# A change to a kernel

A Trainium2 kernel in Tile. Each change is traced through the code before it is run; then its result is given, and at the end why.

## The inputs

From the reference program:

~~~python
D_MODEL = 2048
BATCH = 1
SEQ = 512
DEPTH = 1
N_META = 16
CONV_W = D_MODEL // 2
N_CONV_GROUPS = 16
CONV_K = 3
RWKV_W = D_MODEL // 2
HEAD_N = 64
N_RWKV_HEADS = RWKV_W // HEAD_N
DECAY_LORA = 96
AAA_LORA = 96
GATE_LORA = 256
D_FF = 5632
FFN_K = 3
RMS_EPS = 1e-6
GN_EPS = 64e-5
DECAY_SCALE = math.exp(-0.5)
CONV_COLS = 3 * CONV_W
RWKV_COLS = 3 * RWKV_W + DECAY_LORA + AAA_LORA + GATE_LORA
IN_COLS = CONV_COLS + RWKV_COLS
kernel_name = "hymba_conv_rwkv7_hybrid_layer"
_drawn_inputs = setup_inputs
def setup_inputs(seed: int = 0) -> dict:
    key = jax.random.key(seed)
    ks = jax.random.split(key, 24)
    f32 = jnp.float32
    nrm = lambda k, shape, s: jax.random.normal(k, shape, f32) * s
    d = D_MODEL
    return {
        "x": nrm(ks[0], (BATCH, SEQ, d), 1.0),
        "meta_tokens": nrm(ks[1], (N_META, d), 1.0),
        "g_pre_mix": 1.0 + nrm(ks[2], (d,), 0.05),
        "w_in": nrm(ks[3], (d, IN_COLS), d ** -0.5),
        "conv_w": nrm(ks[4], (CONV_K, CONV_W), CONV_K ** -0.5),
        "mu_rwkv": jax.random.uniform(ks[5], (RWKV_COLS,), f32, 0.1, 0.9),
        "w_decay_up": nrm(ks[6], (DECAY_LORA, RWKV_W), 0.1 * DECAY_LORA ** -0.5),
        "w0": nrm(ks[7], (RWKV_W,), 0.5) - 0.5,
        "a_up": nrm(ks[8], (AAA_LORA, RWKV_W), 0.1 * AAA_LORA ** -0.5),
        "a0": nrm(ks[9], (RWKV_W,), 0.1),
        "g_up": nrm(ks[10], (GATE_LORA, RWKV_W), GATE_LORA ** -0.5),
        "k_k": 0.85 + nrm(ks[11], (RWKV_W,), 0.05),
        "k_a": 1.0 + nrm(ks[12], (RWKV_W,), 0.05),
        "r_k": nrm(ks[13], (N_RWKV_HEADS, HEAD_N), 0.1),
        "ln_x_w": 1.0 + nrm(ks[14], (RWKV_W,), 0.05),
        "ln_x_b": nrm(ks[15], (RWKV_W,), 0.02),
        "w_out": nrm(ks[16], (CONV_W + RWKV_W, d), (CONV_W + RWKV_W) ** -0.5),
        "g_post_mix": 1.0 + nrm(ks[17], (d,), 0.05),
        "g_pre_ffn": 1.0 + nrm(ks[18], (d,), 0.05),
        "w_gate_up": nrm(ks[19], (d, 2 * D_FF), d ** -0.5),
        "conv_ffn": nrm(ks[20], (FFN_K, D_FF), FFN_K ** -0.5),
        "w_down": nrm(ks[21], (D_FF, d), D_FF ** -0.5),
        "g_post_ffn": 1.0 + nrm(ks[22], (d,), 0.05),
    }
def setup_inputs(seed=0):
    import zlib
    import numpy as np
    out = dict(_drawn_inputs(seed))
    spreads = {}
    factors = {'w_decay_up': 8.0,
     'a_up': 3.415,
     'a0': 2.672,
     'k_k': 8.0,
     'ln_x_w': 3.116,
     'ln_x_b': 7.673}
    for name, (base, spread) in spreads.items():
        noise = np.random.default_rng([zlib.crc32(name.encode()), seed]).standard_normal(out[name].shape)
        drawn = base * np.exp(spread * noise) if base else spread * noise
        out[name] = __import__('jax').numpy.asarray(drawn.astype(out[name].dtype))
    for name, factor in factors.items():
        out[name] = (out[name] * factor).astype(out[name].dtype)
    return out
~~~

## The kernel

This version passes the check below. Parts that the changes do not touch are left out, as marked.

~~~python
import heapq
import math
from contextlib import ExitStack, contextmanager
import numpy as np
import concourse.bass as bass
import concourse.tile as tile
from concourse import mybir
F32 = mybir.dt.float32
F32R = mybir.dt.float32r
AF = mybir.ActivationFunctionType
ALU = mybir.AluOpType
AX = mybir.AxisListType
PSUM = bass.MemoryType.PSUM
DRAM = bass.MemoryType.DRAM
D = 2048
SEQ = 512
META = 16
L = SEQ + META
KT = D // 128
# ... lines 20 to 24 left out
T0 = META - 2
TY = L - T0
FF = 5632
NF = FF // 128
GF = 4
NG = NF // GF
# ... lines 31 to 43 left out
HW = 258
HA = 264
# ... lines 46 to 48 left out
LD, L1, L2, PO, FC = 4.5, 3.2, 3.0, 7.0, 0.68
I1, I2, I3, I4, I5, MD = 2.0, 3.5, 4.0, (29.0, 34.0, 34.0, 34.0), 5.0, 0.75
LAG, LATE = 7, 6
PARTS = 3
N1, N2 = 9, 5
LAST = (2, 3), (0,), (1,)
TURN = np.arange(D).reshape(4, KT, 32).transpose(1, 0, 2).reshape(-1)
J4 = 6
# ... lines 57 to 63 stand in the diff
DGE = 2048
TRIES = 8
LAND, GAP = 1.2, {"PE": 0.3, "DVE": 0, "ACT": 0, "POOL": 0, "SP": 0}
RANK = dict.fromkeys(("scan", "load", "inv", "ahead", "last", "prep", "lora", "norm", "lorain", "rkv", "conv"), 2)
class Tile:
    def __init__(self, pool, shape, dtype, kw):
        self.pool, self.shape, self.dtype, self.kw = pool, shape, dtype, kw
        self.key = (pool, kw.get("tag", kw.get("name")))
        self.bufs = kw.get("bufs", pool.bufs)
        self.real = None
        self.uses = []
        if pool.space == "dram":
            self.ids = np.arange(shape[0])
        else:
            g = -(-shape[0] // 32)
            self.ids = np.arange(g * int(np.prod(shape[1:]))).reshape([g] + list(shape[1:]))
        self.size = self.ids.size
    def get(self):
        if self.real is None:
            self.real = self.pool.real.tile(self.shape, self.dtype, **self.kw)
        return self.real
class View:
# ... lines 86 to 88 left out
    def shape(self):
# ... lines 90 to 92 left out
    def __getitem__(self, key):
# ... lines 94 to 98 left out
        else:
            a, b, _ = k[0].indices(parts)
            parts, ids = b - a, ids[(slice(a // 32, -(-b // 32)),) + k[1:]]
        return self.then("__getitem__", (key,), {}, parts, ids)
    def rearrange(self, pattern, **kw):
        if self.tile.pool.space == "dram":
            return self.then("rearrange", (pattern,), kw, self.parts, self.ids)
        sides = []
        for side in pattern.split("->"):
            out, group = [], None
            for w in side.replace("(", " ( ").replace(")", " ) ").split():
                if w == "(":
                    group = []
                elif w == ")":
                    out.append(group)
                    group = None
                elif group is None:
                    out.append([w])
                else:
                    group.append(w)
            sides.append(out)
        size = {}
        for n, group in zip(self.ids.shape, sides[0]):
            known = 1
            for w in group:
                if w in kw:
                    size[w] = kw[w]
                    known *= kw[w]
            for w in group:
                if w not in size:
                    size[w] = n // known
        names = [w for g in sides[0] for w in g]
        ids = self.ids.reshape([size[w] for w in names])
        ids = ids.transpose([names.index(w) for g in sides[1] for w in g])
        ids = ids.reshape([int(np.prod([size[w] for w in g])) for g in sides[1]])
        return self.then("rearrange", (pattern,), kw, self.parts, ids)
# ... lines 135 to 139 left out
    def bitcast(self, dtype):
        return self.then("bitcast", (dtype,), {}, self.parts, self.ids)
    def get(self):
        x = self.tile.get()
        for name, args, kw in self.ops:
            x = getattr(x, name)(*args, **kw)
        return x
# ... lines 147 to 153 left out
    def __init__(self, plan, real, bufs, space="sbuf"):
        self.plan, self.real, self.bufs, self.space = plan, real, bufs, space
    def tile(self, shape, dtype, **kw):
        t = Tile(self, shape, dtype, kw)
        return View(t, (), shape[0], t.ids)
class Engine:
    def __init__(self, plan, name, real):
        self.plan, self.name, self.real = plan, name, real
# ... lines 162 to 168 left out
class Plan:
    def __init__(self, tc):
        self.tc, self.on, self.kept, self.stage, self.rank, self.pe_rank = tc, False, [], 0, 2, 2
# ... lines 172 to 174 left out
    def step(self, rank, pe=None):
        old = self.rank, self.pe_rank
        self.stage += 1
        self.rank, self.pe_rank = rank, rank if pe is None else pe
        yield
        self.rank, self.pe_rank = old
# ... lines 181 to 198 left out
    def slots(self):
        rings, seen = {}, {}
        for x in self.kept:
            for a in [x["out"]] + x["also"] + x["ins"]:
                if isinstance(a, View) and a.tile not in seen and a.tile.pool.space != "dram":
# ... lines 204 to 208 left out
                    old = min(ring, key=lambda t: t.uses[-1][0])
# ... lines 210 to 252 left out
        return tuple(next(i for i in (32, 64, 128) if i >= n) for n in (w.parts, int(np.prod(w.shape[1:]))))
    def two(self, x):
        e = x["engine"].name
        if e == "POOL":
            return x["op"] == "tensor_tensor"
        big = [a for a in x["ins"] if len(a.shape) > 1 and int(np.prod(a.ids.shape)) > 64]
        return e == "DVE" and len(big) > 1 and all(a.tile.pool.space == "sbuf" for a in big)
# ... lines 260 to 267 left out
    def order(self):
        self.slots()
        units, of, last = [], {}, None
# ... lines 271 to 280 left out
        self.units, self.after = units, [[] for _ in units]
        self.before = [{of[j] for x in xs for j in x["deps"]} - {u} for u, xs in enumerate(units)]
# ... lines 283 to 288 left out
        first = self.paths()
        best = None
        for _ in range(TRIES):
# ... lines 292 to 295 left out
            first = self.back(ends)
# ... lines 297 to 301 left out
    def paths(self):
# ... lines 303 to 312 left out
        at = [0.0] * n
# ... lines 314 to 318 left out
    def back(self, ends):
        left, ready = [len(a) for a in self.after], [0.0] * len(self.units)
        wait, go, free = {e: [] for e in HOP}, {e: [] for e in HOP}, dict.fromkeys(HOP, 0.0)
# ... lines 322 to 324 left out
        at = [0.0] * len(self.units)
        for _ in at:
            t, e = min((free[e] if go[e] else max(free[e], wait[e][0][0]), i, e) for i, e in enumerate(HOP)
                       if go[e] or wait[e])[::2]
# ... lines 329 to 340 left out
    def run(self, rank):
        units, cost = self.units, self.cost
        left, ready = [len(b) for b in self.before], [0.0] * len(units)
        wait, go = {e: [] for e in HOP}, {e: [] for e in HOP}
# ... lines 345 to 352 left out
        for _ in units:
            t, e = min((free[e] if go[e] else max(free[e], wait[e][0][0]), i, e) for i, e in enumerate(HOP)
                       if go[e] or wait[e])[::2]
# ... lines 356 to 361 left out
            if e in ("DVE", "POOL") and self.two(x):
                end, two = busy["POOL" if e == "DVE" else "DVE"]
                if two and end > t:
                    aside = [u]
# ... lines 366 to 401 left out
        self.on = False
# ... lines 403 to 410 left out
def hymba(tc, I, out, ysp=None):
    nc = tc.nc
    plan = Plan(tc)
    V, S, G, PE, SP = (Engine(plan, n, e) for n, e in (("DVE", nc.vector), ("ACT", nc.scalar), ("POOL", nc.gpsimd),
                                                       ("PE", nc.tensor), ("SP", nc.sync)))
    ctx = ExitStack()
    def pool(ctx, name, bufs, kind="sbuf"):
        kw = {} if kind == "sbuf" else {"space": PSUM if kind == "psum" else DRAM}
        return Pool(plan, ctx.enter_context(tc.tile_pool(name=name, bufs=bufs, **kw)), bufs, kind)
    cp, ap, wp = pool(ctx, "cp", 1), pool(ctx, "ap", 1), pool(ctx, "wp", 2)
    mp, dp = pool(ctx, "mp", 2, "psum"), pool(ctx, "dp", 1, "dram")
    plan.on = True
# ... lines 423 to 425 left out
    z0 = cp.tile([128, 1], F32, name="z0")
    V.memset(z0, 0.0)
    S.activation(out=z0, in_=z0, func=AF.Copy, scale=1.0)
    def pc(n, i):
        c = COLS[n] + i
        return par[0][:, c:c + 1] if c < NMIX else par[1][:, c - NMIX:c - NMIX + 1]
# ... lines 432 to 434 left out
    def wload(src, into=None):
        raw = wp.tile([128, 2 * HW], F32, name="raw", bufs=3)[:, :512]
        hi, lo = into or (wp.tile([128, 512], F32R, name="whi", bufs=3), wp.tile([128, 512], F32R, name="wlo", bufs=3))
# ... lines 438 to 442 left out
    def gemm(src, mov, spans, first=None, into=None, kept=None, parts=1):
# ... lines 444 to 458 left out
    def run(g):
        for _ in g:
            pass
# ... lines 462 to 470 left out
    def split(x, hi, lo, scale=None):
        if scale is None:
            S.copy(hi, x)
            V.tensor_tensor(out=lo, in0=x, in1=hi.bitcast(F32), op=ALU.subtract)
        else:
            S.activation(out=hi, in_=x, func=AF.Copy, scale=scale)
            V.scalar_tensor_tensor(out=lo, in0=x, scalar=scale, in1=hi.bitcast(F32), op0=ALU.mult, op1=ALU.subtract)
# ... lines 478 to 482 left out
        S.activation(out=r, in_=m, func=AF.Abs_reciprocal_sqrt)
        S.activation(out=q, in_=r, func=AF.Square)
        V.tensor_tensor(out=q, in0=m, in1=q, op=ALU.mult)
    def rms(ss, r, m, q, psp, tag, pb=2, eps=None, o=None):
        n = r.shape[-1]
        ps = psp.tile([128, 512], F32, name="psn", tag=tag, bufs=pb)[:, :n]
# ... lines 489 to 503 left out
    with ExitStack() as ctx1:
# ... lines 505 to 764 left out
        CH = ((0, 9), (9, NC))
        def moves(s, i):
            c0, c1 = CH[i]
# ... lines 768 to 785 left out
        def inverses(s, i):
            c0, c1 = CH[i]
# ... lines 788 to 804 left out
        def load(s):
            inverses(s, 0)
            yield 0, SD
        def inverse(s):
# ... lines 809 to 812 left out
            H = C // 2
# ... lines 814 to 820 left out
            def blocks(x):
                return x.rearrange("q (b e) -> q b e", b=2)[:, :, :H * C].rearrange("q b (s t) -> q b s t", s=H)[:, :, :, :H]
# ... lines 823 to 849 left out
        def scan(s):
# ... lines 851 to 854 left out
            for c in range(NC):
                cur, nxt = SUV[c % 3], SUV[(c + 1) % 3]
                b, c0 = (0, 0) if c < CH[1][0] else (1, CH[1][0])
# ... lines 858 to 1017 left out
        held = None
        while tasks or any(fills) or cur:
# ... lines 1020 to 1022 left out
            go = [t for t in ready if t[4] <= now and (t[1][0] not in ("prep", "norm") or held in (None, t[1]))]
# ... lines 1024 to 1059 left out
        for i, k in enumerate(KORD):
            if k in ylast:
                yr = ylast[k]
            else:
                yr = p1.tile([128, LP], F32, name="rv"[i % 2], bufs=2)[:, :TY]
                SP.dma_start(yr, ysp[k])
            yf.append(a_tiles(i, 2 * HA))
            ys.append([x[:, :TY] for x in yf[i]])
            split(yr, *ys[i])
        plan.give()
# ... lines 1070 to 1076 stand in the diff
        def small(n=258):
            return two()[:, 0, :n]
        def wide(name="raw"):
            if name == "raw":
                return wp.tile([128, 2 * HW], F32, name="raw", bufs=3)
            return p2.tile([128, 2 * HW], F32, name=name, bufs=1)
        def big(tag, dtype=F32R):
            return p2.tile([128, 1024], dtype, name=tag, bufs=WB[tag])
        def rms2(ss, r, o=None):
            n = r.shape[-1]
            m = small(n)
            rms(ss, r, m, small(n), ps2, "d", o=o)
            return m
        def rms1(i):
            o = ps2.tile([128, 512], F32, name="r1p", tag="d", bufs=2)[:, :HY[i][1] - HY[i][0]]
            with plan.step(0):
                rms2([ss[i], sq[i]], r1[i], o)
            r1[i] = o
        def by_half(t):
            return [t[:, i * HW:i * HW + b - a] for i, (a, b) in enumerate(HY)]
        ss, r1 = by_half(wide("hxh")), by_half(wide("hxl"))
        hs = [a_tiles(m, 2 * HA) for m in range(KT)]
        WIN = ((0, 258), (256, TY))
        sq = [None, None]
        def mixed(x, m, i):
            a, b = HY[i]
            sq[i] = ss[i] if m == 0 else small(b - a)
            with plan.step(0 if m >= KT - 2 else 2):
# ... lines 1105 to 1122 stand in the diff
                return [x[:, :258] for x in hs[m]] if i else [b11[:, m, p] for p in range(2)]
            return [x[:, i * HA:i * HA + 258] for x in hs[m]]
        def half(ps, i):
            a, b = HY[i]
            return [(ps[i][:, :b - a], a, b)]
        H = KT // 2
        def block(n):
            t = p2.tile([128, H * 2 * 258 + 32 * (n == 2)], F32R, name=f"tt{n}", bufs=1)
            return t[:, :H * 2 * 258].rearrange("p (a b c) -> p a b c", a=H, b=2)
        def plus(o, x, y):
            V.tensor_tensor(out=o, in0=x, in1=y, op=ALU.add)
        def less(o, x, y):
            V.tensor_tensor(out=o, in0=x, in1=y, op=ALU.subtract)
        def load(src):
            raw = big("R", F32)
            SP.dma_start(raw, src)
            return raw
        def parted(raw, hi=None, lo=None):
            hi, lo = hi or [big("H")], lo or [big("O")]
            n = 1024 // len(hi)
            for i, x in enumerate(hi):
                S.copy(x, raw[:, i * n:i * n + n])
            n = 1024 // len(lo)
            for i, x in enumerate(lo):
                hn = len(hi) * n // 1024
                hp = hi[0][:, i * n:i * n + n] if len(hi) == 1 else hi[i]
                V.tensor_tensor(out=x, in0=raw[:, i * n:i * n + n], in1=hp.bitcast(F32), op=ALU.subtract)
            def at(parts, c, w=128):
                n = 1024 // len(parts)
                return parts[c // n][:, c % n:c % n + w]
            return lambda *c: at(hi, *c), lambda *c: at(lo, *c)
        T2, T3, T4 = (block(n) for n in range(3))
# ... lines 1155 to 1166 left out
        plan.head = HEAD
# ... lines 1168 to 1192 left out
        def product(raw, x, o=None, start=True):
            o = ps2.tile([128, 512], F32, name="u", bufs=2)[:, :258] if o is None else o
            w = parted(raw)
            for p, q in ((0, 0), (0, 1), (1, 0)):
                with plan.step(2, FILL):
                    for j in range(H):
                        PE.matmul(o, w[p](128 * j), x[j][q], start=(start and p == q == j == 0), stop=p == 1 and j == H - 1,
                                  skip_group_check=True)
            return o
        def pair(n):
            a22, a21, a11, a12 = (load(I["w_pair"][n, i]) for i in (3, 2, 0, 1))
            s1 = big("R", F32)
            plus(s1, a21, a22)
            k = two()
            def row(r, i, o, k=None):
                m = MS + 2 * n + r
# ... lines 1209 to 1216 stand in the diff
            row(0, 0, product(a12, Y21), k[:, 0])
            less(a11, s1, a11)
            product(a11, Y2, c, False)
            S.copy(k[:, 1], c)
            less(a21, a22, a11)
            less(a11, a12, a11)
            plus(k[:, 1], product(a11, Y22), k[:, 1])
            product(a21, Y3, c, False)
            S.copy(k[:, 0], c)
            product(a22, Y4, c, False)
            row(1, 0, c)
            o = product(s1, Y1)
            row(0, 1, o, k[:, 1])
            row(1, 1, o, k[:, 0])
        for n in range((KT - 2 - MS) // 2):
# ... lines 1232 to 1250 left out
        for m, (ps, keep) in zip(range(KT - 2, KT), last):
# ... lines 1252 to 1270 left out
        hid = {}
        def chain(f, zg, up, i0=0, i1=2, s=None):
# ... lines 1273 to 1275 left out
            def c0():
                G.tensor_tensor(out=zg[:, n], in0=zg[:, n], in1=rb[:, n], op=ALU.mult)
            def c1():
                if "u" not in s:
                    s["u"] = wide()
                S.activation(out=s["u"][:, w], in_=zg[:, w], func=AF.Copy, scale=pc("conv_ffn", f))
            def c2():
                u = s["u"][:, w]
                for i in (1, 2):
                    V.scalar_tensor_tensor(out=u, in0=zg[:, i + 256 * i0:i + 256 * i1], scalar=pc("conv_ffn", i * NF + f),
                                           in1=u, op0=ALU.mult, op1=ALU.add)
            def c3():
                u = s["u"]
                S.activation(out=u[:, w], in_=u[:, w], func=AF.Silu)
                if isinstance(up, list):
                    for i in range(2):
                        o = u[:, 256 * i:256 * i + 256]
                        V.tensor_tensor(out=o, in0=o, in1=up[i], op=ALU.mult)
# ... lines 1294 to 1305 stand in the diff
            S.copy(zg[:, :256], ps[0][:, :256])
            S.copy(zg[:, 256:TY], ps[1])
            return chain(f, zg, pu)
        def first(f, n):
            t = mp.tile([128, 2, 512], F32, name="mps")
            u = ps2.tile([128, 512], F32, name="u", bufs=2)
            return [t[:, i, :258] for i in range(2)], [u[:, i * 256:i * 256 + 256] for i in range(2)]
# ... lines 1313 to 1316 left out
        ff = [first(0, 0), first(1, 1)]
        w0, w1 = [], []
        for b in range(4):
            def pair(n):
                return [wp.tile([128, 512], F32R, name=n, bufs=3) for _ in range(2)]
            w0.append(parted(load(I["w_gu"][0, b]), None if b < 3 else pair("whi"), None if b < 3 else pair("wlo")))
        for b in range(4):
            if b % 2 == 0:
                t = p2.tile([128, 2, 2, 1024], F32R, name=f"tt{b // 2}", bufs=1)
            w1.append(parted(load(I["w_gu"][1, b]), [t[:, b % 2, 0]], [t[:, b % 2, 1]]))
        def beside():
            yield from residual(1)
            sb = [wide() for _ in range(2)]
# ... lines 1330 to 1355 stand in the diff
                x = normed(two(), j, 0)
                t = normed(wide().rearrange("p (a b) -> p a b", a=2), j, 256)
                less(t, t, x)
                for i in range(2):
                    split(t[:, i], *[y[:, HA:HA + 258] for y in hs[j + i]])
                yield
                u = normed(two(), H + j, 256)
                less(u, u, t)
                split(u, X2[:, j:j + 2, 0], X2[:, j:j + 2, 1])
                yield
                less(x, u, x)
                split(x[:, :, 2:], X3[:, j:j + 2, 0, :256], X3[:, j:j + 2, 1, :256])
                yield
        def last_sum(X2, j, n):
            x = normed(two()[:, :n], H + j, 0)
# ... lines 1371 to 1379 left out
        for i in range(2):
            for f in ((0, 1), (1, 0))[i]:
                for _ in fill(halves2(ff[f], (w0, w1)[f], i)):
# ... lines 1383 to 1386 left out
                    if n % 2 == 0:
                        next(res, None)
        run(res)
        sb, = norms
        for i, (c, d) in enumerate(HY):
            m2 = rms2([x[:, c:d] for x in sb], rb[:, c:d])
            SP.dma_start(msp[2 * i:2 * i + 2].rearrange("(o t) p -> o (t p)", o=1), m2[0:1, 2 - 2 * i:])
        chains = [plain(f, *ff[f]) for f in range(2)]
        T2, T3 = block(0), block(1)
        su = sums(T2, T3)
        tr = turned()
        for f in (2, 3):
            t = mp.tile([128, 2, 512], F32, name="mps")
            ff.append(([t[:, i, :258] for i in range(2)],
                       [ps2.tile([128, 512], F32, name="du"[f - 2], bufs=2)[:, :256] for _ in range(2)]))
            n = 0
            for b in (0, 2, 1, 3):
                w = parted(load(I["w_gu"][f, b]))
                outs = [(ff[f][b // 2][i], i, 2 * (b // 2)) for i in range(2)]
                if f == 3 and b == 1:
                    run(su)
                    su = (last_sum(T2, j, 2) for j in range(0, J4, 2))
                for _ in fill(standard(outs, w, H * (b % 2), x_of, b % 2 == 0, b % 2 == 1)):
                    n += 1
                    if n % 2 == 0:
                        c = next((c for c in chains if c), None)
                        if n % 4 and c:
                            c.pop(0)()
                        else:
                            next(su, None)
                            with plan.step(3):
                                next(tr, None)
            chains.append(plain(f, *ff[f]))
        for c in chains[:3]:
            run(x() for x in c)
# ... lines 1422 to 1428 stand in the diff
        X1 = [[x[:, HA:HA + 258] for x in hs[j]] for j in range(H)]
        X2, X3 = ([[t[:, j, p, :n] for p in range(2)] for j in range(H)] for t, n in ((T2, 258), (T3, 256)))
        X4 = [[x[:, :256] for x in hs[j]] for j in range(H)]
        units = []
# ... lines 1433 to 1456 stand in the diff
                    S.copy(s[n], o)
                return post
            def p3(o):
                s["zg"] = wide()
                plus(s["zg"][:, 256:TY], o, s["u2"])
            def p7(o):
                s["zu"] = wide()
                plus(s["zu"][:, 256:512], o[:, 2:], s["m5"][:, 2:])
            def p2_(o):
                plus(s["zg"][:, :256], o, s["m1"][:, :256])
            def p4(o):
                S.copy(s["zu"][:, :256], o[:, 2:])
            def unit(raw, x, bank, post, go=False):
                u = {}
                def prep():
                    u["w"] = parted(s[raw])
                def pe():
                    if bank is None:
                        o = ps2.tile([128, 512], F32, name="u", bufs=2)[:, :256]
                    else:
                        if not go:
                            s["xy", bank] = mp.tile([128, 2, 512], F32, name="mps")
                        o = s["xy", bank][:, 0, :258]
                    hi, lo = u["w"]
                    y = o[:, 2:] if go and x[0][0].shape[-1] < 258 else o
                    for j in range(H):
                        for q in range(2):
                            PE.matmul(y, hi(128 * j), x[j][q], start=(j == 0 and q == 0 and not go), stop=False,
                                      skip_group_check=True)
                    for j in range(H):
                        PE.matmul(y, lo(128 * j), x[j][0], start=False, stop=j == H - 1, skip_group_check=True)
                    u["o"] = o
                units.append((prep, pe, lambda: post(u["o"])))
            unit("a11", X11, 0, kept("m1"))
# ... lines 1491 to 1497 stand in the diff
            if f < NF - 1:
                def step(i):
# ... lines 1500 to 1507 stand in the diff
                    s["c", i] = chain(f, s["zg"], s["zu"], i, i + 1, two)
                    s["c", i][0]()
                def rest():
                    for i in range(1, 5):
                        s["c", 0][i]()
                at(b + 5, begin, 1)
                at(b + 5, lambda: s["c", 1][1]())
                at(b + 6, begin, 0)
                for i in (2, 3, 4):
                    at(b + 6, lambda i=i: s["c", 1][i]())
                ev["rest"] = rest
        def down_pe(g, t, o, w, ii):
            for i in ii:
                x = hid[g * GF + i]
                for pi, (p, q) in enumerate(((0, 0), (1, 0), (0, 1))):
# ... lines 1523 to 1533 stand in the diff
                k = len(units)
                u = {}
                def get():
                    u["raw"] = load(I["w_down"][g, 2 * n + i])
                at(k - 5, get)
                def prep():
                    u["w"] = parted(u["raw"])
                def pe():
                    if i == 0:
                        b["o"] = [ps2.tile([128, 512], F32, name="dduu"[t], bufs=2) for t in range(SEQ // 128)]
                    for t, o in enumerate(b["o"]):
# ... lines 1545 to 1560 stand in the diff
            at(1 + i, last_sum, T2, j, 1)
        def planned(ks):
            for k in ks:
                with plan.step(2, FILL):
                    if k >= 0:
                        units[k][1]()
                with plan.step(2):
                    if k > 0:
                        units[k - 1][2]()
                    for e in ev.pop(k, []):
# ... lines 1571 to 1577 stand in the diff
                for k in range(K0, len(units) - K1):
                    units[k][1]()
                    units[k - 1][2]()
                    for e in ev.pop(k, []):
                        e()
                    if k + 2 < len(units):
                        units[k + 2][0]()
        plan.on, plan.head = True, HEAD3
        planned(range(len(units) - K1, len(units)))
        with plan.step(1):
            units[-1][2]()
            ev.pop("rest")()
        assert not ev, ev
        wd = []
        def last_w(n):
            if n == len(wd):
                raw = load(I["w_down"][NG - 1, n])
                if n < 2:
                    wd.append(parted(raw))
                else:
                    two = [a_tiles(2 * n - 4 + i, SEQ) for i in range(2)]
                    wd.append(parted(raw, *zip(*two)))
            return wd[n]
        tail = p2.tile([128, 2, D], F32, name="tt0", bufs=1)
        hh, gp = tail[:, 0], tail[:, 1]
        junk = p2.tile([128, 8, 512], F32, name="tt1", bufs=1)
        st = p2.tile([128, 64], F32, name="rb", bufs=1)
        m2 = st[:, :4]
        r3 = {}
        def last_part(i):
            ts = LAST[i]
            def bank(t):
                return ps2.tile([128, 512], F32, name="ud"[t % 2], bufs=2)
            def down_some(t, n, o, ii):
                for f in ii:
                    with plan.step(2, FILL):
                        down_pe(NG - 1, t, o, lambda f: last_w(2 * n + f // 2), (f,))
            early = {(n, t): bank(t) for n in range(0 if i else 2) for t in ts}
            for n, t in early:
                down_some(t, n, early[n, t], range(GF - 1))
            for n in range(D // 512):
                for t in ts:
                    o = early.get((n, t)) or bank(n if len(ts) == 1 else t)
                    down_some(t, n, o, range(GF - 1 if (n, t) in early else 0, GF))
# ... lines 1622 to 1634 stand in the diff
                with plan.step(0):
                    V.tensor_reduce(out=ss, in_=st[:, 4 + 4 * t:8 + 4 * t], axis=AX.X, op=ALU.add)
                    V.scalar_tensor_tensor(out=m, in0=ss, scalar=1.0 / D, in1=m2[:, t:t + 1], op0=ALU.mult, op1=ALU.add)
                    rsqrt_guess(m, r, q)
                    S.activation(out=r, in_=r, func=AF.Copy, scale=-0.5)
                    V.scalar_tensor_tensor(out=o, in0=q, scalar=-3.0, in1=r, op0=ALU.add, op1=ALU.mult)
                r3[t] = o
# ... lines 1642 to 1660 stand in the diff
        SP.dma_start(m2, msp.rearrange("t p -> p t"))
        SP.dma_start(gp, I["gpf"])
        SP.dma_start(hh, out[128:256])
        plan.behind = None
        S.activation(out=m2, in_=m2, func=AF.Copy, scale=EPS)
        for i in range(len(LAST)):
            last_part(i)
            if i + 1 < len(LAST):
                with plan.step(3):
                    for t in LAST[i]:
                        finish(t)
        with plan.step(1):
# ... lines 1673 to 1675 left out
def layout(np, inp):
# ... lines 1677 to 1715 left out
    pi = np.arange(128)[:, None]
# ... lines 1717 to 1724 left out
def kernel(**inputs):
# ... lines 1726 to 1730 left out
    I = {k: nc.dram_tensor(k + "_dram", v.shape, mybir.dt.from_np(v.dtype), kind="ExternalInput").ap()
# ... lines 1732 to 1738 left out
~~~

## The check

Each version is built for the chip and then run in the instruction-level simulator with its race detector on. The run must end, and the outputs must be finite and agree with the reference within bounds. A version can fail by a data race, a semaphore race, a deadlock, NaN or inf, wrong values, a read of memory that it has not written, or a refusal by the build. The simulator fills memory that was never written with NaN and refuses most reads of bytes that still belong to an earlier tile. Tile gives a tile its slot at its first write; tiles of one tag take their slots in the order in which the code first writes them, while other ready work may be reordered; a deadlock over slots is found when the kernel is built.

## Change 1, to the kernel above

~~~diff
--- before.py
+++ after.py
@@ -57,7 +57,7 @@
 K0, K1 = 4, 2
 MS = 6
 MP, JS, HEAD = 2, (0, 0, 3, 3, 2, 0), 8.0
-HEAD3, ENDS = 4.0, (640, 640, 768)
+HEAD3 = 4.0
 HOP = {"PE": 0.6, "DVE": 0.4, "ACT": 0.4, "POOL": 0.4, "SP": 3.0}
 RATE0, RATE = 300e3, 230e3
 FILL = 9
@@ -1070,7 +1070,10 @@
     with ExitStack() as ctx2:
         p2, ps2 = pool(ctx2, "p2", 1), pool(ctx2, "ps2", 1, "psum")
         WB = {"R": 5, "H": 3, "O": 3}
-        h = p2.tile([128, KT, TY], F32, name="acc", bufs=1)
+        h3 = [(m, p2.tile([128, n, TY], F32, name=o, bufs=1)) for m, n, o in ((0, 6, "hb"), (6, 2, "hs"), (8, 8, "acc"))]
+        def h(m, n=0):
+            a, t = next(x for x in reversed(h3) if x[0] <= m)
+            return t[:, m - a:m - a + n] if n else t[:, m - a]
         msp = dp.tile([SEQ // 128, 128], F32, name="msp")
         def two():
             return p2.tile([128, 2, 258], F32, name="q", bufs=3)
@@ -1105,18 +1108,18 @@
                 S.activation(out=sq[i], in_=x, func=AF.Square)
             if 0 < m < KT - 1:
                 G.tensor_tensor(out=ss[i], in0=ss[i], in1=sq[i], op=ALU.add)
-            S.activation(out=h[:, m, a:b], in_=x, func=AF.Copy, scale=pc("g_post", m))
+            S.activation(out=h(m)[:, a:b], in_=x, func=AF.Copy, scale=pc("g_post", m))
         def residual(i):
             a, b = HY[i]
             c, d = WIN[i]
             for m in range(0, KT, 2):
-                x, src = h[:, m:m + 2, a:b], I["xT"][m:m + 2, :, T0 + a:T0 + b]
+                x, src = h(m, 2)[:, :, a:b], I["xT"][m:m + 2, :, T0 + a:T0 + b]
                 V.tensor_tensor(out=x, in0=x, in1=r1[i].unsqueeze(1).to_broadcast([128, 2, b - a]), op=ALU.mult)
                 for n in range(2):
                     G.dma_start(x[:, n], src[n], accum_op=ALU.add)
                 for n in (m, m + 1):
                     with plan.step(1):
-                        split(h[:, n, c:d], *act(n, i), pc("g_ffn", n))
+                        split(h(n)[:, c:d], *act(n, i), pc("g_ffn", n))
                 yield
         def act(m, i):
             if m < KT // 2:
@@ -1209,8 +1212,8 @@
                 a, b = HY[i]
                 o = o[:, 2 * i:]
                 if k is not None:
-                    plus(h[:, m, a:b], o, k[:, 2 * i:])
-                    o = h[:, m, a:b]
+                    plus(h(m)[:, a:b], o, k[:, 2 * i:])
+                    o = h(m)[:, a:b]
                 mixed(o, m, i)
             c = product(a11, Y11, mp.tile([128, 2, 512], F32, name="mps")[:, 0, :258])
             S.copy(k[:, 0], c)
@@ -1294,12 +1297,46 @@
                 else:
                     V.tensor_tensor(out=u[:, w], in0=u[:, w], in1=up[:, w], op=ALU.mult)
             def c4():
-                if f not in hid:
-                    if f % GF < 3:
-                        hid[f] = [wp.tile([128, 512], F32R, name=n, bufs=3) for n in ("whi", "wlo")]
-                    else:
-                        hid[f] = [p2.tile([128, 2 * HW], F32R, name=n, bufs=1)[:, :SEQ] for n in ("hxh", "hxl")]
-                split(s["u"][:, w], *[x[:, w] for x in hid[f]])
+                if f // GF in (0, NG - 1):
+                    if f not in hid:
+                        if f % GF < 3:
+                            hid[f] = [wp.tile([128, 512], F32R, name=n, bufs=3) for n in ("whi", "wlo")]
+                        else:
+                            hid[f] = [p2.tile([128, 2 * HW], F32R, name=n, bufs=1)[:, :SEQ] for n in ("hxh", "hxl")]
+                    split(s["u"][:, w], *[x[:, w] for x in hid[f]])
+                    return
+                i = f % 2
+                old = kept_h[:, i]
+                if f % GF < 2:
+                    S.copy(old, s["u"][:, :512])
+                    return
+                u = s["u"][:, :512]
+                if i:
+                    b = [p2.tile([128, 2 * HW], F32R, name=n, bufs=1)[:, :SEQ] for n in ("hxh", "hxl")]
+                else:
+                    b = [wp.tile([128, 512], F32R, name=n, bufs=3) for n in ("whi", "wlo")]
+                c = [hb[:, 1536 * i + 768 * k:1536 * i + 768 * k + 768] for k in range(2)]
+                split(u, *b)
+                t = wide()[:, :512]
+                less(t[:, :256], u[:, 256:], old[:, 256:])
+                plus(t[:, 256:], t[:, :256], old[:, :256])
+                less(u[:, :256], u[:, :256], t[:, 256:])
+                split(t, *[x[:, :512] for x in c])
+                split(u[:, :256], *[x[:, 512:] for x in c])
+                for n, x, a in (("X21", b, 0), ("X22", b, 256), ("T3", c, 0), ("T2", c, 256), ("T4", c, 512)):
+                    hid[f // GF, n, i] = [y[:, a:a + 256] for y in x]
+            def c5():
+                i = f % 2
+                old = kept_h[:, i]
+                a = [wp.tile([128, 512], F32R, name=n, bufs=3) for n in ("whi", "wlo")]
+                t = wide()[:, :256]
+                less(t, old[:, 256:], old[:, :256])
+                split(old[:, :256], *[x[:, :256] for x in a])
+                split(t, *[x[:, 256:] for x in a])
+                for n, c in (("X11", 0), ("T1", 256)):
+                    hid[f // GF, n, i] = [y[:, c:c + 256] for y in a]
+            if f // GF not in (0, NG - 1) and f % GF < 2:
+                return [c0, c1, c2, c3, c4, c5]
             return [c0, c1, c2, c3, c4]
         def plain(f, ps, pu):
             zg = wide()
@@ -1330,26 +1367,26 @@
             for j in range(H):
                 for n in (2 * j, 2 * j + 1):
                     x = sb[j % 2] if n < 4 and n % 2 == 0 else two().rearrange("p a b -> p (a b)")
-                    S.activation(out=x[:, :TY], in_=h[:, n], func=AF.Square)
+                    S.activation(out=x[:, :TY], in_=h(n), func=AF.Square)
                     if x is not sb[j % 2]:
                         V.tensor_tensor(out=sb[j % 2][:, :TY], in0=sb[j % 2][:, :TY], in1=x[:, :TY], op=ALU.add)
                 yield
             norms.append(sb)
         def turned():
             for m in range(0, KT, 4):
-                for i in range(0, SEQ, 256):
-                    t = big("R", F32)
-                    v = t.rearrange("p (j m c) -> p j m c", j=8, m=4)
+                for i in range(0, SEQ, 128):
+                    t = p2.tile([128, 2 * HW], F32, name=("hxh", "hxl")[i // 128 % 2], bufs=1)[:, :512]
+                    v = t.rearrange("p (j m c) -> p j m c", j=4, m=4)
                     for k in range(4):
-                        V.transpose(v[:, :, k], h[:, m + k, 2 + i:258 + i].rearrange("p (j c) -> p j c", j=8))
+                        V.transpose(v[:, :, k], h(m + k)[:, 2 + i:130 + i].rearrange("p (j c) -> p j c", j=4))
                     for q in range(4):
                         c = 512 * q + 32 * m
-                        SP.dma_start(out[i:i + 256, c:c + 128].rearrange("(j b) c -> b j c", j=8),
-                                     t[32 * q:32 * q + 32].rearrange("p (j c) -> p j c", j=8))
+                        SP.dma_start(out[i:i + 128, c:c + 128].rearrange("(j b) c -> b j c", j=4),
+                                     t[32 * q:32 * q + 32].rearrange("p (j c) -> p j c", j=4))
                     yield
         def normed(o, m, c):
             for i in range(o.shape[1]):
-                S.activation(out=o[:, i], in_=h[:, m + i, c:c + 258], func=AF.Copy, scale=pc("g_ffn", m + i))
+                S.activation(out=o[:, i], in_=h(m + i)[:, c:c + 258], func=AF.Copy, scale=pc("g_ffn", m + i))
             return o
         def sums(X2, X3):
             for j in range(0, H, 2):
@@ -1422,7 +1459,11 @@
         run(su)
         with plan.step(3):
             run(tr)
-        acc = p2.tile([128, SEQ // 128, D], F32, name="acc", bufs=1)
+        acc = p2.tile([128, 2, D], F32, name="acc", bufs=1)
+        hb = p2.tile([128, 3072], F32R, name="hb", bufs=1)
+        kept_h = p2.tile([128, 2, 512], F32, name="hs", bufs=1)
+        accd = dp.tile([2, 128, D], F32, name="accd")
+        acce = dp.tile([2, 128, D // 2], F32, name="acce")
         X11 = [act(j, 0) for j in range(H)]
         X21 = [[x[:, :256] for x in hs[H + j]] for j in range(H)]
         X22 = [[x[:, HA:HA + 258] for x in hs[H + j]] for j in range(H)]
@@ -1433,24 +1474,26 @@
         ev = {}
         def at(k, fn, *a):
             ev.setdefault(k, []).append(lambda: fn(*a))
+        def blocks(b, s, src):
+            def get(n, i):
+                s[n] = load(src(i))
+            def total(o, x, y, op):
+                V.tensor_tensor(out=s[o], in0=s[x], in1=s[y], op=op)
+            def s1():
+                s["s1"] = s["a21"]
+                G.dma_start(s["s1"], src(3), accum_op=ALU.add)
+            at(b - 7, get, "a21", 2)
+            at(b - 5, s1)
+            at(b - 4, get, "a11", 0)
+            at(b - 3, get, "a22", 3)
+            at(b - 2, get, "a12", 1)
+            at(b - 1, total, "a11", "s1", "a11", ALU.subtract)
+            at(b, total, "s1", "a12", "a11", ALU.subtract)
+            at(b + 1, total, "a11", "a22", "a11", ALU.subtract)
         def seven(f):
             b = len(units)
             s = {}
-            def get(n, i):
-                s[n] = load(I["w_gu"][f, i])
-            def total(e, o, x, y, op):
-                e.tensor_tensor(out=s[o], in0=s[x], in1=s[y], op=op)
-            def s1():
-                s["s1"] = big("R", F32)
-                total(V, "s1", "a21", "a22", ALU.add)
-            at(b - 6, get, "a22", 3)
-            at(b - 5, get, "a21", 2)
-            at(b - 4, get, "a11", 0)
-            at(b - 2, s1)
-            at(b - 2, get, "a12", 1)
-            at(b - 1, total, V, "a11", "s1", "a11", ALU.subtract)
-            at(b, total, G, "a21", "a22", "a11", ALU.subtract)
-            at(b, total, V, "s1", "a12", "a11", ALU.subtract)
+            blocks(b, s, lambda i: I["w_gu"][f, i])
             def kept(n):
                 def post(o):
                     s[n] = small()
@@ -1491,7 +1534,7 @@
             unit("s1", X1, 1, kept("m5"))
             unit("a11", X2, 0, kept("u2"), True)
             unit("s1", X22, 1, p3, True)
-            unit("a21", X3, 0, p7, True)
+            unit("a11", X3, 0, p7, True)
             unit("a12", X21, None, p2_)
             unit("a22", X4, 0, p4, True)
             e = len(units)
@@ -1500,8 +1543,10 @@
                     if i == 0:
                         s["chain"] = chain(f, s["zg"], s["zu"])
                     s["chain"][i]()
-                for i in range(5):
-                    at(e - 1 + (i if i < 4 or f % GF else 9), step, i)
+                g = f // GF
+                n = 6 if 0 < g < NG - 1 and f % GF < 2 else 5
+                for i in range(n):
+                    at(e - 1 + (i if i < n - 1 or f % GF else 9 if g == 1 else 11 if n == 6 else 16), step, i)
             else:
                 two = {}
                 def begin(i):
@@ -1523,11 +1568,58 @@
                     PE.matmul(o, x[q][:, 128 * t:128 * t + 128], w(i)[p](512 * (i % 2), 512), start=(i == 0 and pi == 0),
                               stop=(i == GF - 1 and pi == 2))
         def add_up(g, t, n, o):
-            x = acc[:, t, 512 * n:512 * n + 512]
-            if g == 0:
-                S.copy(x, o)
-            else:
-                V.tensor_tensor(out=x, in0=x, in1=o, op=ALU.add)
+            x = total(t, n)
+            V.tensor_tensor(out=x, in0=x, in1=o, op=ALU.add)
+        def total(t, n):
+            if t > 1:
+                return acc[:, t - 2, 512 * n:512 * n + 512]
+            return acc01[0][:, 2048 * (1 - t) + 512 * n:2048 * (1 - t) + 512 * n + 512] if t or n < 2 else acc01[1][:, n - 2]
+        def away(o, to, first):
+            for t in range(2):
+                x = two().rearrange("p a b -> p (a b)")[:, :512] if t else wide()[:, :512]
+                S.copy(x, o[t])
+                if first:
+                    SP.dma_start(to(t), x)
+                else:
+                    G.dma_start(to(t), x, accum_op=ALU.add)
+        def down7(g, e):
+            b = len(units)
+            s = {}
+            blocks(b, s, lambda i: I["w_down"][g, 4 * e + i])
+            def here(h):
+                def post(o):
+                    for t in range(2):
+                        x = acc[:, t, 1024 * e + 512 * h:1024 * e + 512 * h + 512]
+                        V.tensor_tensor(out=x, in0=x, in1=o[t], op=ALU.add)
+                return post
+            def there(h):
+                return lambda o: away(o, lambda t: accd[t, :, 1024 * e + 512 * h:1024 * e + 512 * h + 512], False)
+            def aside(o):
+                away(o, lambda t: acce[t, :, 512 * e:512 * e + 512], g == 1)
+            def unit(raw, x, bank, post, go=False):
+                u = {}
+                def prep():
+                    u["w"] = parted(s[raw])
+                def pe():
+                    if not go:
+                        s["o", bank] = [ps2.tile([128, 512], F32, name="ud"[bank ^ e], bufs=2) for _ in range(2)]
+                    o = s["o", bank]
+                    w = u["w"]
+                    for pi, ps in enumerate((((0, 0), (0, 1)), ((1, 0),))):
+                        for t in range(2):
+                            for i in range(2):
+                                for k, (p, q) in enumerate(ps):
+                                    PE.matmul(o[t], hid[g, x, i][q][:, 128 * t:128 * t + 128], w[p](512 * i, 512),
+                                              start=(not go and pi == i == k == 0), stop=(pi == i == 1),
+                                              skip_group_check=True)
+                units.append((prep, pe, lambda: post(s["o", bank])))
+            unit("a11", "X11", 0, there(0))
+            unit("s1", "T1", 1, here(1))
+            unit("a11", "T2", 0, here(0), True)
+            unit("s1", "X22", 1, here(0), True)
+            unit("a11", "T3", 0, aside, True)
+            unit("a12", "X21", 1, there(0))
+            unit("a22", "T4", 0, there(1), True)
         def down(g, n):
             b = {}
             def part(i):
@@ -1545,16 +1637,33 @@
                         down_pe(g, t, o, lambda _: u["w"], (2 * i, 2 * i + 1))
                 def post():
                     if i:
-                        for t, o in enumerate(b["o"]):
-                            add_up(g, t, n, o)
+                        away(b["o"][:2], lambda t: accd[t, :, 512 * n:512 * n + 512], True)
+                        for t in range(2):
+                            S.copy(acc[:, t, 512 * n:512 * n + 512], b["o"][2 + t])
                 units.append((prep, pe, post))
             for i in range(2):
                 part(i)
+        acc01 = []
+        def reload():
+            acc01.extend([p2.tile([128, 3072], F32, name="hb", bufs=1), p2.tile([128, 2, 512], F32, name="hs", bufs=1)])
+            SP.dma_start(acc01[0][:, :2048], accd[1])
+            SP.dma_start(acc01[0][:, 2048:], accd[0, :, :1024])
+            SP.dma_start(acc01[1].rearrange("p n c -> p (n c)"), accd[0, :, 1024:])
+            for t in range(2):
+                G.dma_start(acc[:, t].rearrange("p (e h c) -> p e h c", e=2, h=2)[:, :, 1],
+                            acce[t].rearrange("p (e c) -> p e c", e=2), accum_op=ALU.add)
         for f in range(4, NF):
             seven(f)
             if f % GF == 0:
-                for n in range(D // 512):
-                    down(f // GF - 1, n)
+                g = f // GF - 1
+                if g:
+                    for e in range(2):
+                        down7(g, e)
+                else:
+                    for n in range(D // 512):
+                        down(g, n)
+                if g == NG - 2:
+                    at(len(units) + 3, reload)
         for i, k in enumerate((0, 1, 2, 3, 4)):
             at(k, chains[3][i])
         for i, j in enumerate(range(J4, H)):
@@ -1571,7 +1680,7 @@
                         e()
                     if 0 <= k + 2 < len(units):
                         units[k + 2][0]()
-        planned(range(-6, K0))
+        planned(range(-7, K0))
         plan.give()
         with tc.manual_schedule(engines={mybir.EngineType.PE}):
             with tc.manual_schedule(engines={mybir.EngineType.DVE, mybir.EngineType.Activation, mybir.EngineType.Pool}):
@@ -1622,13 +1731,13 @@
                     with plan.step(0 if n == 3 else 2):
                         add_up(NG - 1, t, n, o)
                         if i == 0 and n == 1 and t == ts[0]:
-                            V.tensor_scalar(out=z0, in0=acc[:, t, :1], scalar1=0.0, scalar2=1.0, op0=ALU.mult, op1=ALU.add)
+                            V.tensor_scalar(out=z0, in0=acc[:, 0, :1], scalar1=0.0, scalar2=1.0, op0=ALU.mult, op1=ALU.add)
                             S.activation(out=z0, in_=z0, func=AF.Abs_reciprocal_sqrt)
-                        x = acc[:, t, 512 * n:512 * n + 512]
+                        x = total(t, n)
                         S.activation(out=junk[:, 2 * n + t % 2], in_=x, func=AF.Square,
                                      accum_out=st[:, 4 + 4 * t + n:5 + 4 * t + n])
                     with plan.step(3):
-                        (V if n == 3 else G).tensor_tensor(out=x, in0=x, in1=gp[:, 512 * n:512 * n + 512], op=ALU.mult)
+                        (G if i == 0 and n < 3 else V).tensor_tensor(out=x, in0=x, in1=gp[:, 512 * n:512 * n + 512], op=ALU.mult)
             for t in ts:
                 a = st[:, 20 + 8 * t:28 + 8 * t]
                 ss, m, r, q, o = (a[:, k:k + 1] for k in range(5))
@@ -1642,19 +1751,19 @@
         def finish(t):
             to = out[128 * t:128 * t + 128]
             if t != LAST[-1][0]:
-                S.activation(out=acc[:, t], in_=acc[:, t], func=AF.Copy, scale=r3[t])
-                G.dma_start(to, acc[:, t], accum_op=ALU.add)
+                for y, a in ([(acc[:, t - 2], 0)] if t else [(acc01[0][:, 2048:], 0), (acc01[1].rearrange("p n c -> p (n c)"), 1024)]):
+                    S.activation(out=y, in_=y, func=AF.Copy, scale=r3[t])
+                    G.dma_start(to[:, a:a + y.shape[1]], y, accum_op=ALU.add)
                 return
-            a = 0
-            for i, n in enumerate(ENDS):
-                x = acc[:, t, a:a + n]
-                if i < 2:
-                    V.scalar_tensor_tensor(out=x, in0=x, scalar=r3[t], in1=hh[:, a:a + n], op0=ALU.mult, op1=ALU.add)
-                    SP.dma_start(to[:, a:a + n], x)
-                else:
-                    S.activation(out=x, in_=x, func=AF.Copy, scale=r3[t])
-                    G.dma_start(to[:, a:a + n], x, accum_op=ALU.add)
-                a += n
+            x = total(t, 3)
+            S.activation(out=x, in_=x, func=AF.Copy, scale=r3[t])
+            G.tensor_tensor(out=x, in0=x, in1=hh[:, 1536:], op=ALU.add)
+            for n in range(3):
+                x = total(t, n)
+                V.scalar_tensor_tensor(out=x, in0=x, scalar=r3[t], in1=hh[:, 512 * n:512 * n + 512], op0=ALU.mult,
+                                       op1=ALU.add)
+                SP.dma_start(to[:, 512 * n:512 * n + 512], x)
+            SP.dma_start(to[:, 1536:], total(t, 3))
         for n in range(4):
             last_w(n)
         plan.behind = max(x["i"] for x in plan.kept if x["engine"].name == "SP")
~~~

### Trace

1. Hunks in order.
- `ENDS` goes.
- `h` becomes three tiles: tag `hb` (m 0-5), `hs` (m 6-7), `acc` (m 8-15), each `[128, n, 514]` F32, bufs 1. `mixed`, `residual`, `row`, `beside` and `normed` call `h(m)`.
- `c4` and the new `c5` form Winograd operands of the hidden layer in `whi`/`wlo` (3 slots each), `hxh`/`hxl`, `hb`, `kept_h`.
- `turned` stages in `hxh`/`hxl`, 128 tokens at a time.
- `acc` shrinks to `[128, 2, D]`. New are `hb` (F32R, 3072), `kept_h` and DRAM `accd`, `acce`.
- `blocks` forms weight sums in `R` with an accumulating DMA.
- Chain step times change.
- `total`, `away`, `down7` and `reload` are new. `down` serves g=0 only.
- `planned` starts at -7.
- `last_part` and `finish` use `total`.

2. `h(m, 2)` is called at even m. Pairs (4,5), (6,7) and (8,9) each lie in one tile. The old `acc` tag was 16·514·4 = 32896 B, and the new tags hold 12336 + 4112 + 16448 = 32896 B, each at least as large as the later tiles (12288, 4096, 16384).

3. Weights in `blocks`. `s1` = A21+A22 is accumulated in place at b-5, F32 into F32 on GpSimd. The Trainium skill, "DMA: Bandwidth & Descriptors", gives accumulation to that queue only.
- `prep` of unit k is traced at k-2, after the events. A11 is split at b-2 and S1 at b-1.
- At b-1, `a11` := S1-A11 = S2, split at b.
- At b, `s1` := A12-S2 = S4, split at b+1.
- At b+1, `a11` := A22-S2, split at b+2.
- A12 is split at b+3 and A22 at b+4.

`seven` gets the old values, with the fifth unit renamed to `"a11"` to match. The earliest event is 0-7, which `range(-7, K0)` covers.

4. Algebra of `down7`, with hid as the left factor L. Tokens halve the rows, and features 0-1 and 2-3 halve the columns. `old` is L11|L21 and `u` is L12|L22. Then T1 = L21-L11, T3 = L22-L21, T2 = L11+L22-L21, T4 = L12-T2. The weights W11, W21, W12, W22 are assumed to be a11, a12, a21, a22; the `w_down` packing sits in `layout` lines that are left out.
- Products: M1 = L11·W11, M5 = T1·S1, M6 = T2·S2, M3 = L22·S4, M7 = T3·(A22-S2), M2 = L12·W21, M4 = T4·W22.
- C21 (`here(0)` twice) = M1+M6+M3. The L11 coefficient is W11+S2 = S1, not zero.
- That forces the other reading: S1 = A21+A22, S2 = S1-A11. Taking A = Wᵀ blocks, the standard form is C = A·X with T1 = X12-X11, T2 = X22-T1.
- Here X11 = L11, X12 = L21 (tokens), X21 = L12, X22 = L22. X22-T1 = L22-L21+L11, which is T2.
- Step 5 recomputes the L11 count.

5. Correction. M1+M6 has L11 coefficient A11+S2 = S1, and C12 = M1+M6+M5+M3 also needs M5, with coefficient -S1. In the code M3 runs with `go=True` on bank 1, on top of M5, so the second `here(0)` adds M5+M3. The total is U5 = M1+M6+M5+M3: first feature half, second token half.
- `here(1)` adds M5, and `aside` adds M1+M6+M7 through `acce` into h=1, giving U7.
- `there(0)` twice gives M1+M2.
- `there(1)` gives M1+M6+M7 plus the T4 product. T4 = L12-T2 is the negated standard T4, so the sign is right.

The algebra closes.

6. PSUM. Bank pairs `"ud"[bank ^ e]` take two slots each. M2 reopens bank 1 after M3's post, one unit earlier. Each `o[t]` is a whole bank with one `start`. For e=1, M1 takes `d`, freed by M2's post. `seven`'s `u` tile comes five units after M2(e=1) on `u`. Both ring orders hold.

7. `R` ring, 5 slots, 4 tiles per block, last reads at b+1 (a21), b+2 (a11), b+4 (a22), b+3 (a12). The next block has b' = b+7 and loads at b, b+3, b+4, b+5.
- At b the fifth slot is taken.
- At b+3 two slots are free.
- At b+4 and b+5 further slots are free.
- After `down` with g=0, b' = b+15, and those loads fall at b+2..b+9, one read three steps after each. At b+4 a22, a12, raw0, raw1 and raw2 are live: five, which fits.

8. Timing of hid, g=1. Take seven(8) at b, with down7 at b+7..b+20.
- f=7's `c4` is at b+3, since e-1+4 = b-1+4. It writes X21/X22/T3/T2/T4 for i=1.
- f=5's `c5` and f=4's `c5` (at e-1+9) come earlier.
- All keys exist before b+7.

`whi` count: f=4 `a`, f=5 `a`, f=6 `b` make three, and f=7 uses `hxh`. For g=1, f=4's `c5` is at 6+9 = 15. `down(0)` occupies units 7..14, so hid[0..2] are released by then.

For f=8, `c5` is at b+6+11 = b+17. X11/T1 of f=4 are last read at unit b+15 (e=1, M5), so a slot is free. f=9's `c5` is at b+32, after unit b+19 released f=6's tile. f=8's `c4` writes `kept_h[:, 0]` at b+10; its last reader was f=6's `c4`.

9. Last group. For f=40, n=5 and `c4` is at e-1+16 = b+22, after down7(9) ends at b+20. `reload` is at b+24, after the final posts at b+21. The F32R `hb` is last read at b+20, and `kept_h` by f=39's `c4`, so both slots pass on.

10. `raw` ring, 3 slots. For f=40, `u` is held from b+7 to b+22. `zg` is last read at `c2` (b+8) and `zu` at `c3` (b+9). At b+7 the tiles `zg`, `zu` and `u` fill the ring. M1's post, at step b+8, calls `wide()` before the b+8 events, so its slot is freed only by `c2`.
- The ACT copy waits for `c2` on DVE, which needs `c1` (ACT, b+7, earlier) and `c0`.
- DVE work traced ahead of `c2` at b+8 does not need that copy, so no cycle forms.
- In `c4` of f=6 (b'+10), `u`, `t` and the next `zg` (from b'+11) fit.
- `c5` of f=5 at b'+11 meets f=6's `zg` only.

The ring is tight but live.

11. First writes.
- `accd` is fully written by g=0's plain DMAs. `acce` is plain at g==1 and accumulates afterwards. Ordering on these pool tiles is Tile's.
- `acc` is first written by `S.copy` at g=0.
- `total(1, n)` gives columns 0..2048, holding accd[1]. `total(0, 0..1)` gives 2048..3072, and `total(0, 2..3)` gives `acc01[1]`. These match `reload`.
- `z0` reads `acc[:, 0]` with t=2.
- `finish(1)` adds `hh` and stores all four quarters.

12. `turned`. `r1` in `hxl` is overwritten by PSUM tiles or finished by `residual`. hid[3] is written at unit 4, after `run(tr)`. The views are 4·4·32 = 512 columns and 128 rows = 4·32, so the shapes agree. `big("R")` pressure drops.

13. Operands. The `split` outputs are F32R from ACT and DVE, and GpSimd compute touches only SBUF. `here` has one PSUM input.

14. Weighing. No certain fault appears in the printed lines. The possible faults, in order, are a slot deadlock on `raw` at b+8 under the manual schedule, then wrong values if the unseen `w_down` packing does not hold the four blocks. The riskiest new access is the reuse of `whi` by f=8's `c5`, closed by the delay `11 if n == 6`, two steps after unit b+15. The forecast is a pass, with moderate confidence.

Verdict before the run: it passes the check (chance of passing: 57 in 100).

### Result

The version passed the check. It also gave the right result on a Trainium2 chip.

## Why change 1 passed

A near version deadlocked:

~~~text
DeadlockException: Deadlock detected!
Tile R_15095 (needed by I-15096, InstStreamTranspose from kernel.py::167) is waiting for a slot of tag 'R' (without tag= or offset=, a tile's tag is its name) of pool 'p2' (bufs=5); all of that tag's slots are held by R_14608, R_14661, R_14797, R_14855, R_15030.
If the tiles on a line above must be live at the same time, raise bufs= for their tag or give some of them another tag.
  line 1831, in kernel: with tile.TileContext(nc, schedule_with_timeline_sim=True) as tc:
~~~

From that version to this one (the hunks that bear on the fault; 8 others are left out):

~~~diff
--- before.py
+++ after.py
@@ -1372,13 +1373,16 @@
                 yield
             norms.append(sb)
-        def turned(m, i):
-            t = big("R", F32)
-            v = t.rearrange("p (j m c) -> p j m c", j=8, m=4)
-            for k in range(4):
-                V.transpose(v[:, :, k], h(m + k)[:, 2 + i:258 + i].rearrange("p (j c) -> p j c", j=8))
-            for q in range(4):
-                c = 512 * q + 32 * m
-                SP.dma_start(out[i:i + 256, c:c + 128].rearrange("(j b) c -> b j c", j=8),
-                             t[32 * q:32 * q + 32].rearrange("p (j c) -> p j c", j=8))
+        def turned():
+            for m in range(0, KT, 4):
+                for i in range(0, SEQ, 128):
+                    t = p2.tile([128, 2 * HW], F32, name=("hxh", "hxl")[i // 128 % 2], bufs=1)[:, :512]
+                    v = t.rearrange("p (j m c) -> p j m c", j=4, m=4)
+                    for k in range(4):
+                        V.transpose(v[:, :, k], h(m + k)[:, 2 + i:130 + i].rearrange("p (j c) -> p j c", j=4))
+                    for q in range(4):
+                        c = 512 * q + 32 * m
+                        SP.dma_start(out[i:i + 128, c:c + 128].rearrange("(j b) c -> b j c", j=4),
+                                     t[32 * q:32 * q + 32].rearrange("p (j c) -> p j c", j=4))
+                    yield
         def normed(o, m, c):
             for i in range(o.shape[1]):
@@ -1428,4 +1432,5 @@
         T2, T3 = block(0), block(1)
         su = sums(T2, T3)
+        tr = turned()
         for f in (2, 3):
             t = mp.tile([128, 2, 512], F32, name="mps")
@@ -1447,10 +1452,15 @@
                         else:
                             next(su, None)
+                            with plan.step(3):
+                                next(tr, None)
             chains.append(plain(f, *ff[f]))
         for c in chains[:3]:
             run(x() for x in c)
         run(su)
+        with plan.step(3):
+            run(tr)
         acc = p2.tile([128, 2, D], F32, name="acc", bufs=1)
-        hb = p2.tile([128, 4096], F32R, name="hb", bufs=1)
+        hb = p2.tile([128, 3072], F32R, name="hb", bufs=1)
+        kept_h = p2.tile([128, 2, 512], F32, name="hs", bufs=1)
         accd = dp.tile([2, 128, D], F32, name="accd")
         acce = dp.tile([2, 128, D // 2], F32, name="acce")
@@ -1630,14 +1644,13 @@
             for i in range(2):
                 part(i)
-        later = []
+        acc01 = []
         def reload():
-            x = p2.tile([128, 2, D], F32, name="hb", bufs=1)
+            acc01.extend([p2.tile([128, 3072], F32, name="hb", bufs=1), p2.tile([128, 2, 512], F32, name="hs", bufs=1)])
+            SP.dma_start(acc01[0][:, :2048], accd[1])
+            SP.dma_start(acc01[0][:, 2048:], accd[0, :, :1024])
+            SP.dma_start(acc01[1].rearrange("p n c -> p (n c)"), accd[0, :, 1024:])
             for t in range(2):
-                SP.dma_start(x[:, t], accd[t])
                 G.dma_start(acc[:, t].rearrange("p (e h c) -> p e h c", e=2, h=2)[:, :, 1],
                             acce[t].rearrange("p (e c) -> p e c", e=2), accum_op=ALU.add)
-            later.append(x)
-        for i, k in enumerate((3, 5, 7, 8, 8, 9, 9, 10)):
-            at(k, turned, (8, 12, 0, 4)[i // 2], 256 * (i % 2))
         for f in range(4, NF):
             seven(f)
~~~

Tag `R` is the ring that the message names. The code sets `WB = {"R": 5, ...}`, and each `blocks` call takes four slots through `get`, while the plain `down` adds a load per unit. By the trace order of `planned`, all five slots are held at steps 8 and 9 and again at 15 and 16. At step 8 they are four `w_down` loads and f=5's `a21`. The change keeps that count at five: `s["s1"] = s["a21"]` accumulates in place, and `turned` stages in `name=("hxh", "hxl")[i // 128 % 2]` and is finished by `run(tr)` before the unit loop.

The near version kept `t = big("R", F32)` in `turned` and called it through `at(k, turned, ...)` at steps 3, 5, 7, 8, 8, 9, 9, 10. By the printed load schedule, the loads live at steps 8 and 9 alone take all five slots. Its message fits: `R_15095`, needed by the transpose I-15096, waits while five tiles hold tag `R`. The holders are likely weight loads whose release is queued behind that transpose, since the VectorE subtract in `parted` reads `raw` in the hand-ordered stretch; the message does not name that edge.

The deciding rule comes from the message and the code: tiles of one tag that must be live together cannot exceed `bufs`. The starting kernel also staged in `R`, but ran `turned` before the loop.

The trace in hindsight. Steps 7 and 12 decided it: `R` counted to five, and `turned` moved out of `R`. Step 12 gave that one line.

False steps:
- Step 4, "C21 (`here(0)` twice) = M1+M6+M3": the second `here(0)` carries M5+M3; step 5 corrects it.
- Step 6, "five units after M2(e=1) on `u`": M2 is the sixth unit of `down7` and the `u` tile belongs to the sixth unit of the next `seven`, so it comes seven units after; the ring order holds all the same.
- Step 7, "a22, a12, raw0, raw1 and raw2 are live" at b+4: `a12` is already split by unit 5's `prep` at step 3, so four are live there; the ring is full at steps 8 and 9, where f=5's `a21` joins four `w_down` loads, which the step did not count.

Step 4 assumed the left-out `w_down` packing; step 11 rested on Tile's DRAM ordering. The pass settles both and the `raw` doubt of step 10.

To carry over. When a change moves loads or staging tiles among the steps of a hand-ordered loop, count the live tiles of each shared tag at every step against its `bufs`, including the steps where two load schedules overlap.
